# A change to a kernel

A Trainium2 kernel in Tile for eight cores. Each change is traced through the code before it is run; then its result is given, and at the end why.

## The inputs

From the reference program:

~~~python
D_MODEL = 1024
BATCH = 1
SEQ = 128
DEPTH = 2
DEC_BATCH = 1
DEC_SEQ = 512
PAST_LEN = 128
GRID_W = 64
POOL_WINDOWS = (2, 4, 8, 16)
POOL_GROUPS = 4
POOL_CH = D_MODEL // 16
POOL_WIDTH = POOL_GROUPS * POOL_CH
FNET_HEADS = 4
FNET_CH = D_MODEL // 16
FNET_WIDTH = FNET_HEADS * FNET_CH
ATTN_HEADS = 4
QK_DIM = D_MODEL // 16
V_DIM = 2 * QK_DIM
Q_WIDTH = ATTN_HEADS * 2 * QK_DIM
ATTN_WIDTH = ATTN_HEADS * V_DIM
IN_WIDTH = POOL_WIDTH + FNET_WIDTH + 2 * Q_WIDTH + ATTN_WIDTH
MIX_WIDTH = POOL_WIDTH + FNET_WIDTH + ATTN_WIDTH
IN_SPLITS = (POOL_WIDTH, POOL_WIDTH + FNET_WIDTH, POOL_WIDTH + FNET_WIDTH + Q_WIDTH, POOL_WIDTH + FNET_WIDTH + 2 * Q_WIDTH)
D_FF = 2816
N_MOD = 9
ROPE_BASE = 10000.0
ROPE_AXIS_DIM = QK_DIM // 2
Q_BLOCK = 128
ATTN_SCALE = QK_DIM ** -0.5
EPS = 1e-6
kernel_name = 'hybrid_pool_fourier_diffattn_prefix_step'
_drawn_inputs = setup_float32
def setup_float32(seed: int = 0) -> dict:
    key = jax.random.key(0)
    ks = jax.random.split(key, 25)
    def nrm(i, shape, s):
        return jax.random.normal(ks[i], shape, jnp.float32) * s
    return {
        'x_prompt': nrm(0, (BATCH, SEQ, D_MODEL), 1.0),
        'x_sample': nrm(1, (DEC_BATCH, DEC_SEQ, D_MODEL), 1.0),
        'cache_k': nrm(2, (DEC_BATCH, DEPTH, PAST_LEN, ATTN_HEADS, 2 * QK_DIM), 1.0),
        'cache_v': nrm(3, (DEC_BATCH, DEPTH, PAST_LEN, ATTN_HEADS, V_DIM), 1.0),
        'c': nrm(4, (DEC_BATCH, D_MODEL), 1.0),
        'c_ctx': nrm(5, (D_MODEL,), 1.0),
        'norm_g': 1.0 + nrm(6, (DEPTH, 3, D_MODEL), 0.1),
        'ada_w': nrm(7, (DEPTH, D_MODEL, N_MOD * D_MODEL), 0.5 * D_MODEL ** -0.5),
        'ada_b': nrm(8, (DEPTH, N_MOD * D_MODEL), 0.02),
        'ffn1_wi': nrm(9, (DEPTH, D_MODEL, 2 * D_FF), D_MODEL ** -0.5),
        'ffn1_wo': nrm(10, (DEPTH, D_FF, D_MODEL), D_FF ** -0.5),
        'ffn2_wi': nrm(11, (DEPTH, D_MODEL, 2 * D_FF), D_MODEL ** -0.5),
        'ffn2_wo': nrm(12, (DEPTH, D_FF, D_MODEL), D_FF ** -0.5),
        'w_in': nrm(13, (DEPTH, D_MODEL, IN_WIDTH), D_MODEL ** -0.5),
        'w_out': nrm(14, (DEPTH, MIX_WIDTH, D_MODEL), MIX_WIDTH ** -0.5),
        'q_norm_g': 1.0 + nrm(15, (DEPTH, QK_DIM), 0.1),
        'k_norm_g': 1.0 + nrm(16, (DEPTH, QK_DIM), 0.1),
        'lam_q1': nrm(17, (DEPTH, QK_DIM), 0.1),
        'lam_k1': nrm(18, (DEPTH, QK_DIM), 0.1),
        'lam_q2': nrm(19, (DEPTH, QK_DIM), 0.1),
        'lam_k2': nrm(20, (DEPTH, QK_DIM), 0.1),
        'attn_out_g': 1.0 + nrm(21, (DEPTH, V_DIM), 0.1),
        'pool_w': nrm(22, (DEPTH, POOL_GROUPS, POOL_CH, POOL_CH), POOL_CH ** -0.5),
        'pool_scale': 1.0 + nrm(23, (DEPTH, POOL_WIDTH), 0.1),
        'fnet_w': nrm(24, (DEPTH, FNET_HEADS, FNET_CH, FNET_CH), FNET_CH ** -0.5),
    }
def setup_float32(seed=0):
    import zlib
    import numpy as np
    out = dict(_drawn_inputs(seed))
    spreads = {}
    factors = {'q_norm_g': 5.733,
     'lam_q1': 8.0,
     'lam_k1': 7.757,
     'lam_q2': 2.868,
     'lam_k2': 8.0,
     'attn_out_g': 2.683,
     'pool_scale': 2.994}
    for name, (base, spread) in spreads.items():
        noise = np.random.default_rng([zlib.crc32(name.encode()), seed]).standard_normal(out[name].shape)
        drawn = base * np.exp(spread * noise) if base else spread * noise
        out[name] = jnp.asarray(drawn.astype(out[name].dtype))
    for name, factor in factors.items():
        out[name] = (out[name] * factor).astype(out[name].dtype)
    return out
def setup_inputs():
    return {k: jnp.asarray(v).astype(jnp.bfloat16) for k, v in setup_float32(0).items()}
~~~

## The kernel

This version passes the check below. Parts that the changes do not touch are left out, as marked.

~~~python
import math
import numpy as np
import ml_dtypes
import concourse.bass as bass
from concourse import mybir
from concourse.kernels.custom_comms.mesh import tile_mesh_allgather_device, tile_mesh_alltoall_device
BF = mybir.dt.bfloat16
F32 = mybir.dt.float32
ALU = mybir.AluOpType
ACTF = mybir.ActivationFunctionType
AX = mybir.AxisListType
GROUPS = [list(range(8))]
# ... lines 13 to 16 left out
EPS = 1e-6
SCALE = 64 ** -0.5
LAM_INIT = [0.8 - 0.6 * math.exp(-0.3 * l) for l in range(2)]
P_, S0, S1 = 0, 1, 2
STREAMS = [(512, 128, 1, 0), (0, 256, 2, 1), (256, 256, 2, 1)]
FT = [(0, 128), (128, 128), (256, 96)]
# ... lines 23 to 39 left out
def _tables():
# ... lines 41 to 68 left out
    for r in range(8):
        for L in (512, 128):
            if r < 4:
                m1, m2 = pool(L, (2, 4, 8, 16)[r]), np.zeros((L, L))
            else:
                m1, m2 = dft(L)
# ... lines 75 to 93 left out
    return dict(cos=_bf(cos), sin=_bf(sin), rotT=_bf(rot.T), big=_bf(big), small=_bf(small), ac=_bf(ac),
                mask=mask, sel=sel, blk=_bf(blk), ident=_bf(np.eye(128)))
def kernel(tc, ins, outs):
    nc = tc.nc
    V, S, P, T, SY = nc.vector, nc.scalar, nc.gpsimd, nc.tensor, nc.sync
# ... lines 99 to 102 left out
    with ExitStack() as es:
        wp = es.enter_context(tc.sbuf_pool(name="wp", bufs=1))
        ap = es.enter_context(tc.sbuf_pool(name="ap", bufs=2))
        pz = es.enter_context(tc.psum_pool(name="pz", bufs=2))
        py = es.enter_context(tc.psum_pool(name="py", bufs=2))
        pm = es.enter_context(tc.psum_pool(name="pm", bufs=2))
        es.enter_context(tc.manual_schedule(engines={ET.PE, ET.Activation, ET.DVE, ET.SP, ET.Pool}))
        def wt(shape, name, dt=BF):
            return wp.tile(shape, dt, name=name)
        def at(shape, name, dt=BF, bufs=None):
            return ap.tile(shape, dt, name=name) if bufs is None else ap.tile(shape, dt, name=name, bufs=bufs)
        def zt():
            return pz.tile([128, 2, 512], F32, name="zt")
        def yt(shape=(128, 512), dt=F32):
            return py.tile(list(shape), dt, name="yt")
        def mt(shape=(128, 512), dt=F32):
            return pm.tile(list(shape), dt, name="mt")
        def bcast(dst, src, pattern, stream):
            tile_mesh_allgather_device(tc, dst, src, pattern, replica_groups=GROUPS, stream=stream)
        last = [None]
        def mm(*a, **k):
            last[0] = T.matmul(*a, **k)
        def load(out, in_, gate=None):
            d = SY.dma_start(out=out, in_=in_)
            g = last[0] if gate is None else gate
            if g is not None and gate is not False:
# ... lines 129 to 134 stand in the diff
        adas = [[None] * 3 for _ in range(2)]
        def load_ada(l, g, gate=None):
            a, b = ADA[g]
            adas[l][g] = wp.tile([128, (b - a) * 128], BF, name=f"ada{g}")
            load(adas[l][g][:], ins["ada_w"][l, :, a * 128:b * 128], gate)
        load_ada(0, 0, False)
        ident = wt([128, 128], "ident")
        load(ident[:], con["ident"][:, :], False)
        xs_raw = wt([128, 4, 128], "xs_raw")
        xp_raw = wt([128, 128], "xp_raw")
        vec_raw = wt([12, 128], "vec_raw")
        load(xp_raw[:], ins["x_prompt"][0, :, :], False)
        load(vec_raw[0:6, :], ins["norm_g"][:, :, :].rearrange("l s f -> (l s) f"), False)
        adab_raw = [wt([72, 128], f"adab_raw{l}") for l in range(2)]
        load(adab_raw[0][:], ins["ada_b"][0, :].rearrange("(g p) -> g p", p=128), False)
        load(xs_raw[:], ins["x_sample"][0, :, :].rearrange("(t p) f -> p t f", p=128), False)
        wi, wo = {}, {}
        def load_wi(l, which, j, gate=None):
            if j == 0:
                wi[l, which] = wt([128, 8, 2, FC], f"wi{which}")
            src = ins[f"ffn{which}_wi"]
            load(wi[l, which][:, :, j, :], src[l, :, bass.ds(pid * FC + j * FF, FC)].rearrange("(k p) f -> p k f", p=128),
                 gate)
        def load_wo(l, which, gate=None):
            o = wt([128, 3, D], f"wo{which}")
            so = ins[f"ffn{which}_wo"]
            load(o[:, 0:2, :], so[l, 0:256, :].rearrange("(k p) f -> p k f", p=128), gate)
            load(o[0:96, 2, :], so[l, 256:352, :], gate)
            wo[l, which] = o
        load_wi(0, 1, 0, False)
        ones = wt([128, 1], "ones")
        V.memset(ones[:], 1.0)
        neghalf = wt([128, 16], "neghalf", F32)
        V.memset(neghalf[:], -0.5)
        cond = wt([128, 2], "cond")
        S.activation(cond[:], cond_raw[:], ACTF.Silu)
        mods = [wt([128, 72, 2], f"mods{l}", F32) for l in range(2)]
        ownm = [wt([128, 9, 2], f"ownm{l}", F32) for l in range(2)]
        gmod = [wt([128, 3, 2], f"gmod{l}", F32) for l in range(2)]
        adab = [wt([128, 72], f"adab{l}", F32) for l in range(2)]
        vec = wt([128, 12], "vec", F32)
        adrc = {}
        def ada_mm(l, g):
            a, b = ADA[g]
            n = (b - a) * 2
            ps = mt((128, n))
            for i in range(b - a):
                mm(ps[:, 2 * i:2 * i + 2], adas[l][g][:, i * 128:(i + 1) * 128], cond[:], start=True, stop=True)
            part = at([128, n], f"adpart{g}", F32, bufs=1)
            r = V.tensor_copy(part[:], ps[:])
            rc = at([128, 8, n], f"adrecv{g}", F32, bufs=1)
            bcast(rc[:], part[:], "R p f -> S p R f", "ada")
            adrc[l, g] = rc
            return r
        def ada_post(l, g):
            a, b = ADA[g]
            rc = adrc[l, g]
            mv = mods[l][:, a:b, :]
            r = V.tensor_reduce(mv.rearrange("p g c -> p (g c)"), rc[:].rearrange("p r f -> p f r"), axis=AX.X, op=ALU.add)
            V.tensor_tensor(mv, mv, adab[l][:, a:b].unsqueeze(2).to_broadcast([128, b - a, 2]), op=ALU.add)
            m0, m1 = a // 8, b // 8
            V.tensor_copy(ownm[l][:, m0:m1, :].unsqueeze(2),
                          mv.rearrange("p (m k) c -> p m k c", k=8)[:, :, bass.ds(pid, 1), :])
            for s in range(3):
                if m0 <= 3 * s + 1 < m1:
                    V.scalar_tensor_tensor(gmod[l][:, s, :], ownm[l][:, 3 * s + 1, :], 1.0,
                                           vec[:, 3 * l + s:3 * l + s + 1].to_broadcast([128, 2]), op0=ALU.add, op1=ALU.mult)
                if s != 1 and m0 <= 3 * s + 2 < m1:
                    V.tensor_scalar(ownm[l][:, 3 * s + 2, 0:1], ownm[l][:, 3 * s + 2, 0:1], 0.25, None, op0=ALU.mult)
                    V.tensor_scalar(ownm[l][:, 3 * s + 2, 1:2], ownm[l][:, 3 * s + 2, 1:2], 0.5, None, op0=ALU.mult)
            return r
        xT = wt([128, 640], "xT", F32)
        HO = [2, 0, 0]
        hT = [wt([128, 8, HO[i] + n + 2 * t], f"hT{i}") for i, (_, n, t, _c) in enumerate(STREAMS)]
        yrecv = [wt([128, 8, n], f"yrecv{i}") for i, (_, n, t, _c) in enumerate(STREAMS)]
        msgs, sqs = [None] * 3, [None] * 3
        def norm_sq(ci):
            c0, n, t, c = STREAMS[ci]
            msgs[ci] = at([128, n + 2 * t], f"msg{ci}", bufs=1)
            sqs[ci] = at([128, n], f"sq{ci}", bufs=1)
            S.activation(sqs[ci][:], xT[:, c0:c0 + n], ACTF.Square)
        def norm_msg(l, s, ci):
            c0, n, t, c = STREAMS[ci]
            return V.tensor_scalar(msgs[ci][:, 0:n], xT[:, c0:c0 + n], gmod[l][:, s, c:c + 1], None, op0=ALU.mult)
        def norm_ss(ci):
            c0, n, t, c = STREAMS[ci]
            ps = mt((128, t))
            for i in range(t):
                mm(ps[:, i:i + 1], sqs[ci][:, i * 128:(i + 1) * 128], ones[:], start=True, stop=True)
            hl = msgs[ci][:, n:n + 2 * t].rearrange("p (t j) -> p t j", j=2)
            V.tensor_copy(hl[:, :, 0], ps[:])
            V.tensor_tensor(hl[:, :, 1], ps[:], hl[:, :, 0], op=ALU.subtract)
        def norm_send(l, s, ci):
            if ci == P_:
                V.tensor_copy(hT[P_][:, :, 0:2], mods[l][:, 24 * s:24 * s + 8, :])
            bcast(hT[ci][:, :, HO[ci]:], msgs[ci][:], "R p f -> S p R f", f"h{ci}")
        def norm_a(l, s, ci):
            norm_sq(ci)
            norm_msg(l, s, ci)
# ... lines 234 to 247 stand in the diff
            rb = at([128, t], f"rb{ci}")
            V.tensor_copy(rb[:], rs[:])
            ps = mt((128, n))
            for i in range(t):
                mm(ps[:, i * 128:(i + 1) * 128], rb[:, i:i + 1].to_broadcast([128, 128]), ident[:], start=True, stop=True)
            rT = at([128, width], f"rT{ci}", bufs=1)
# ... lines 254 to 270 stand in the diff
                g = at([128, n], f"g{ci}_{f}", bufs=1)
                if pr:
                    u = at([128, n], "gu", bufs=1)
                    V.tensor_scalar(u[0:fm], tt[0:fm, 0, :], cb[0:fm, f, 0, c:c + 1], None, op0=ALU.add)
                    th = at([128, n], "gth")
                    S.activation(th[0:fm], u[0:fm], ACTF.Tanh, scale=0.5)
                    v = at([128, n], "gv")
                    V.scalar_tensor_tensor(v[0:fm], tt[0:fm, 1, :], cb[0:fm, f, 1, c:c + 1], u[0:fm], op0=ALU.add, op1=ALU.mult)
                    def fin_():
                        V.scalar_tensor_tensor(g[0:fm], th[0:fm], 1.0, v[0:fm], op0=ALU.add, op1=ALU.mult)
                else:
                    sl = at([128, n], f"sl{ci}")
                    S.activation(sl[0:fm], tt[0:fm, 0, :], ACTF.Silu, bias=cb[0:fm, f, 0, c:c + 1])
                    def fin_():
                        V.scalar_tensor_tensor(g[0:fm], tt[0:fm, 1, :], cb[0:fm, f, 1, c:c + 1], sl[0:fm], op0=ALU.add,
# ... lines 286 to 334 stand in the diff
        def residual(l, s, ci, y):
            c0, n, t, c = STREAMS[ci]
            dst = fin[ci][:] if l == 1 and s == 2 else xT[:, c0:c0 + n]
            V.scalar_tensor_tensor(dst, y, ownm[l][:, 3 * s + 2, c:c + 1], xT[:, c0:c0 + n], op0=ALU.mult, op1=ALU.add)
        def recv(l, s, ci):
            c0, n, t, c = STREAMS[ci]
            r = yrecv[ci]
            V.tensor_tensor(r[:, 0:4, :], r[:, 0:4, :], r[:, 4:8, :], op=ALU.add)
            V.tensor_tensor(r[:, 0:2, :], r[:, 0:2, :], r[:, 2:4, :], op=ALU.add)
            u1 = at([128, n], f"u1_{ci}", F32, bufs=1)
            V.tensor_tensor(u1[:], r[:, 0, :], r[:, 1, :], op=ALU.add)
            residual(l, s, ci, u1[:])
        def final(ci):
            c0, n, t, c = STREAMS[ci]
            tm = at([128, t, 128], f"tm{ci}", bufs=1)
            ps = mt((128, t, 128), BF)
            for i in range(t):
                T.transpose(ps[:, i, :], fin[ci][:, i * 128:(i + 1) * 128], ident[:])
            V.tensor_copy(tm[:], ps[:])
            full = ap.tile([128, t, 8, 128], BF, name=f"full{ci}", tag=f"snd{ci}", bufs=1)
            bcast(full[:], tm[:], "R p t f -> S p t R f", f"h{ci}")
            fv = full[:].rearrange("p t r f -> p t (r f)")
            if ci == P_:
# ... lines 358 to 361 left out
        def load_win(l):
            a = wt([128, 8, 2, 128], "wqk_")
            b = wt([128, 8, 192], "wvu_")
            win = ins["w_in"]
            def cols(first, n, scale, sh=0):
                base = ((pid >> 1) & 3) * scale + first if sh else pid * scale + first
                return win[l, :, bass.ds(base, n)].rearrange("(k p) f -> p k f", p=128)
            load(a[:, :, 1, :], cols(1024, 128, 128, 1))
            load(a[:, :, 0, :], cols(512, 128, 128, 1))
            load(b[:, :, 0:128], cols(1536, 128, 128, 1))
            load(b[:, :, 128:192], cols(0, 64, 64))
            wqk[l], wvu[l] = a, b
        def load_small(l):
            kraw[l] = wt([128, 128], "kraw_")
            vraw[l] = wt([128, 128], "vraw_")
            load(kraw[l][:], ins["cache_k"][0, l, :, 0, :])
            load(vraw[l][:], ins["cache_v"][0, l, :, 0, :])
# ... lines 379 to 381 left out
            load(polw[l][:], ins["pool_w"][l, bass.ds(pid & 3, 1), :, :].rearrange("o c d -> (o c) d"))
            load(fnew[l][:], ins["fnet_w"][l, bass.ds(pid & 3, 1), :, :].rearrange("o c d -> (o c) d"))
            load(pscl[l][:], ins["pool_scale"][l, bass.ds((pid & 3) * 64, 64)].rearrange("(p o) -> p o", o=1))
        def load_wout(l):
# ... lines 386 to 401 left out
        def load_tabs():
            load(rotT[:], con["rotT"][:, :])
            load(blk[:], con["blk"][:, :])
            load(ac[:], own("ac"))
            load(mask[:], own("mask"))
            load(sel[:], own("sel"))
            load(small[:], own("small"))
        def load_lam():
# ... lines 410 to 414 left out
        def prep_lam_a():
# ... lines 416 to 418 left out
        def prep_lam_b():
# ... lines 420 to 426 left out
        def prep_sin():
# ... lines 428 to 431 left out
        def prep_mix(l):
            kT = wt([128, 640], "kT_")
            vv = wt([128, 5, 192], "vv_")
            tp = mt((128, 128), BF)
# ... lines 436 to 449 left out
            sc = wt([64, 1], "sc_", F32)
# ... lines 451 to 456 left out
        def prep_cos(l):
# ... lines 458 to 462 left out
        def prep_cvu(l):
# ... lines 464 to 473 left out
        def mix_in(l, ci):
# ... lines 475 to 477 left out
            pr = ci == P_
            off = HO[ci]
            rs, _ = rstd_a(ci)
# ... lines 481 to 498 left out
            rT = rstd_b(ci, rs, w)
# ... lines 500 to 513 left out
            z2 = yt((128, t, 192))
# ... lines 515 to 517 left out
            nt = t + 1
# ... lines 519 to 525 left out
            for i in range(t):
                dst = mc["vP"][:] if pr else mc["vv"][:, 1 + (ci - 1) * 2 + i, :]
# ... lines 528 to 530 left out
            for i in range(nt):
                for a in range(2):
                    mm(px[a * 64:a * 64 + 64, i * 128:(i + 1) * 128], rr[:, i, a:a + 1].to_broadcast([128, 64]), ident[:],
                       start=True, stop=True)
            qn = at([128, w], "hn_qn")
            V.scalar_tensor_tensor(qn[:, 0:n], tq[:, 0:n], cb[:, 0, c:c + 1], px[:, 0:n], op0=ALU.add, op1=ALU.mult)
            V.scalar_tensor_tensor(qn[:, n:w], tq[:, n:w], cb[:, 1, c:c + 1], px[:, n:w], op0=ALU.add, op1=ALU.mult)
            if pr:
                V.tensor_scalar(mc["kP"][:], qn[:, 0:n], mc["kg"], None, op0=ALU.mult)
                V.tensor_scalar(mc["q"][:, 256:320], qn[:, bass.ds(half * 64 + 128, 64)], mc["qg"][:], None, op0=ALU.mult)
                yield
                return
            yield
            rp = mt((128, w))
            mm(rp[:, 0:n], mc["rk"][:], qn[:, 0:n], start=True, stop=True)
            mm(rp[:, n:w], mc["rq"][:], qn[:, n:w], start=True, stop=True)
            m1 = at([128, w], "hn_m1", bufs=1)
            V.tensor_tensor(m1[:], qn[:], coskq[:, ci - 1, :], op=ALU.mult)
            m2 = at([128, w], "hn_m2", bufs=1)
            V.tensor_tensor(m2[:], rp[:], sinkq[:, ci - 1, :], op=ALU.mult)
            k0 = 128 + (ci - 1) * 256
            V.tensor_tensor(mc["kT"][:, k0:k0 + 256], m1[:, 0:n], m2[:, 0:n], op=ALU.add)
            q0 = (ci - 1) * 128
            V.tensor_tensor(mc["q"][:, q0:q0 + 128], m1[:, n:w], m2[:, n:w], op=ALU.add)
            yield
        urecv = wt([64, 8, 640], "urecv")
        orecv = wt([128, 8, 320], "orecv")
        def umix(l, pr):
            mc = mixc[l]
            n = 128 if pr else 512
            ps = yt()
            for j in range(2):
                if pr:
                    mm(ps[j * 64:j * 64 + 64, 0:128], mc["vP"][:, 128:192], small[:, j * 128:(j + 1) * 128], start=True,
                       stop=True)
                else:
                    for i in range(4):
                        mm(ps[j * 64:j * 64 + 64, :], mc["vv"][:, 1 + i, 128:192], big[:, i, j * 512:(j + 1) * 512],
                           start=i == 0, stop=i == 3)
            st = at([128, n], f"ust{n}", bufs=1)
            S.activation(st[:], ps[:, 0:n], ACTF.Copy)
            yield
            ps = yt()
            mm(ps[0:64, 0:n], mc["ast"][:], st[:], start=True, stop=True)
            um = at([64, n], f"um{n}", bufs=1)
            S.activation(um[:], ps[0:64, 0:n], ACTF.Copy, scale=mc["sc"][:])
            bcast(urecv[:, :, 512:640] if pr else urecv[:, :, 0:512], um[:], "R p f -> S p R f", "mu")
            yield
        def attend(l, q0, m, pr):
            mc = mixc[l]
            kT, q = mc["kP"] if pr else mc["kT"], mc["q"]
            nk = 128 if pr else 640
# ... lines 583 to 612 stand in the diff
                v = mc["vP"][:, 0:128] if pr else mc["vv"][:, i, 0:128]
                mm(po[0:m, 0:128], wT[:, i * m:(i + 1) * m], v, start=i == 0, stop=i == nt - 1)
# ... lines 615 to 622 stand in the diff
            on = at([128, 128], f"on{tag}")
            V.tensor_scalar(on[0:m], po[0:m, 0:128], rr[0:m], None, op0=ALU.mult)
            yield
            tp = mt((128, 128), BF)
            T.transpose(tp[:, 0:m], on[0:m, :], ident[0:m, 0:m])
            om = at([128, m], f"om{tag}")
            V.tensor_scalar(om[:], tp[:, 0:m], mc["og"][:], None, op0=ALU.mult)
            bcast(orecv[:, :, q0:q0 + m], om[:], "R p f -> S p R f", "mo")
            yield
        def newcache(l):
            mc = mixc[l]
            tp = mt((128, 128), BF)
            T.transpose(tp[:], mc["kP"][:], ident[:])
            kv = at([128, 128], "kv", bufs=1)
            V.tensor_scalar(kv[:], tp[:], sel[:, 0:1], None, op0=ALU.mult)
            V.scalar_tensor_tensor(kv[:], mc["vP"][:, 0:128], sel[:, 1:2], kv[:], op0=ALU.mult, op1=ALU.add)
            kr = wt([128, 8, 128], f"kvrecv{l}")
            bcast(kr[:], kv[:], "R p f -> S p R f", "kv")
            return kr
        def store_cache(l, kr):
            v = kr[:].rearrange("p (h s) f -> p h s f", s=2)
            SY.dma_start(out=outs[2][0, l, :, :, :], in_=v[:, :, 0, :])
            SY.dma_start(out=outs[3][0, l, :, :, :], in_=v[:, :, 1, :])
        def mix_out(l, ci):
            c0, n, t, c = STREAMS[ci]
# ... lines 648 to 658 stand in the diff
                    f()
        def nx(g):
# ... lines 661 to 700 stand in the diff
            V.tensor_copy(vec[:, 6:12], tp[:, 6:12])
            tp = mt((128, 72), BF)
            T.transpose(tp[:], adab_raw[1][:], ident[0:72, 0:72])
            V.tensor_copy(adab[1][:], tp[:])
        def load_rope():
            load(cosT[:], con["cos"][:, :])
# ... lines 707 to 764 stand in the diff
            next(us)
# ... lines 766 to 823 stand in the diff
~~~

## The check

Each version is built for the chip and then run in the instruction-level simulator with its race detector on. The run must end, and the outputs must be finite and agree with the reference within bounds. A version can fail by a data race, a semaphore race, a deadlock, NaN or inf, wrong values, a read of memory that it has not written, or a refusal by the build. The simulator fills memory that was never written with NaN and refuses most reads of bytes that still belong to an earlier tile. Tile gives a tile its slot at its first write; tiles of one tag take their slots in the order in which the code first writes them, while other ready work may be reordered; a deadlock over slots is found when the kernel is built.

## Change 1, to the kernel above

~~~diff
--- before.py
+++ after.py
@@ -129,6 +129,9 @@
                 tc.add_manual_dep(d.ins, g.ins.name,
                                   mybir.DependencyInfo(mybir.DependencyClass.Sync, mybir.DependencyReason.DATA),
                                   reason="load order")
+        warm = wt([128, 1], "warm")
+        V.memset(warm[:], 0.0)
+        S.activation(warm[:], warm[:], ACTF.Silu)
         cond_raw = wt([128, 2], "cond_raw")
         S.dma_start(out=cond_raw[:, 0:1], in_=ins["c_ctx"][:].rearrange("(p o) -> p o", o=1))
         S.dma_start(out=cond_raw[:, 1:2], in_=ins["c"][:, :].rearrange("o p -> p o"))
@@ -234,14 +237,26 @@
         def norm_b(l, s, ci):
             norm_ss(ci)
             norm_send(l, s, ci)
-        def rstd_a(ci):
+        def newton(out, x, shape):
+            I32 = mybir.dt.int32
+            sh, a = at(shape, "nw_s", I32), at(shape, "nw_a", F32)
+            V.tensor_scalar(sh[:], x[:].bitcast(I32), 1, None, op0=ALU.logical_shift_right)
+            V.tensor_scalar(out[:].bitcast(I32), sh[:], -1, 0x5F3759DF, op0=ALU.mult, op1=ALU.add)
+            for _ in range(2):
+                V.scalar_tensor_tensor(a[:], out[:], -0.5, out[:], op0=ALU.mult, op1=ALU.mult)
+                V.tensor_tensor(a[:], a[:], x[:], op=ALU.mult)
+                V.scalar_tensor_tensor(out[:], a[:], 1.5, out[:], op0=ALU.add, op1=ALU.mult)
+        def rstd_a(ci, dve=False):
             _, n, t, _c = STREAMS[ci]
             ss = at([128, t], f"ss{ci}", F32)
             r = V.tensor_reduce(ss[:], hT[ci][:, :, HO[ci] + n:].rearrange("p r (t j) -> p t r j", j=2), axis=AX.XY,
                                 op=ALU.add)
             V.tensor_scalar(ss[:], ss[:], 1.0 / D, EPS, op0=ALU.mult, op1=ALU.add)
             rs = at([128, t], f"rs{ci}", F32)
-            P.tensor_tensor(rs[:], ss[:], neghalf[:, 0:t], op=ALU.pow)
+            if dve:
+                newton(rs, ss, [128, t])
+            else:
+                P.tensor_tensor(rs[:], ss[:], neghalf[:, 0:t], op=ALU.pow)
             return rs, r
         def rstd_b(ci, rs, width):
             _, n, t, _c = STREAMS[ci]
@@ -254,17 +269,17 @@
             S.activation(rT[:, 0:n], ps[:], ACTF.Copy)
             return rT
         cbs = {}
-        def ffn(l, s, ci):
+        def ffn(l, s, ci, first=False):
             c0, n, t, c = STREAMS[ci]
             which = 1 if s == 0 else 2
-            w, o = wi[l, which], wo[l, which]
+            w = wi[l, which]
             h = hT[ci]
             pr = ci == P_
             off = HO[ci]
             if pr:
                 cbs[l, s] = wt([128, 3, 2, 2], f"cb{which}", F32)
             cb = cbs[l, s]
-            rs, _ = rstd_a(ci)
+            rs, _ = rstd_a(ci, first)
             rT = None
             gs, pend = [], []
             def gate(f, fm, tt):
@@ -286,49 +301,82 @@
                                                op1=ALU.mult)
                 gs.append(g)
                 pend.append(fin_)
-            for f, (f0, fm) in enumerate(FT):
-                z = zt()
-                for j in range(2):
-                    for k in range(8):
-                        mm(z[0:fm, j, 0:off + n], w[:, k, j, f0:f0 + fm], h[:, k, 0:off + n], start=k == 0, stop=k == 7)
-                if f == 0:
-                    rT = rstd_b(ci, rs, n)
+            def wi_mm(z, j, f):
+                f0, fm = FT[f]
+                for k in range(8):
+                    mm(z[0:fm, j, 0:off + n], w[:, k, j, f0:f0 + fm], h[:, k, 0:off + n], start=k == 0, stop=k == 7)
+            def consume(f, z):
+                f0, fm = FT[f]
+                if f:
+                    pend[f - 1]()
                 if pr:
                     V.tensor_copy(cb[0:fm, f, :, :], z[0:fm, :, 0:2])
                 tt = at([128, 2, n], f"tt{ci}")
                 V.tensor_tensor(tt[0:fm], z[0:fm, :, off:off + n], rT[0:fm, 0:n].unsqueeze(1).to_broadcast([fm, 2, n]),
                                 op=ALU.mult)
                 gate(f, fm, tt)
-                if f:
-                    pend[f - 1]()
-                if f < 2:
-                    yield
+            if first:
+                z = zt()
+                zs = [z[:, :, f * 130:(f + 1) * 130] for f in range(3)]
+                for j in range(2):
+                    for f in range(3):
+                        wi_mm(zs[f], j, f)
+                    if j == 0:
+                        rT = rstd_b(ci, rs, n)
+                        yield
+                for f in range(3):
+                    consume(f, zs[f])
+                yield
+            elif pr:
+                z0 = zt()
+                for j in range(2):
+                    wi_mm(z0, j, 0)
+                yield
+                z1 = zt()
+                for j in range(2):
+                    wi_mm(z1, j, 1)
+                rT = rstd_b(ci, rs, n)
+                consume(0, z0)
+                consume(1, z1)
+                yield
+                z2 = zt()
+                for j in range(2):
+                    wi_mm(z2, j, 2)
+                consume(2, z2)
+            else:
+                for f in range(3):
+                    z = zt()
+                    for j in range(2):
+                        wi_mm(z, j, f)
+                    if f == 0:
+                        rT = rstd_b(ci, rs, n)
+                    consume(f, z)
+                    if f < 2:
+                        yield
             pend[2]()
             yield
             snd = ap.tile([128, 8, n], BF, name=f"snd{ci}", tag=f"snd{ci}", bufs=1)
             nd = 512 // n
-            pair = [yt(), yt()]
-            def yb(dst, d, fs, i):
-                for f in fs:
-                    f0, fm = FT[f]
-                    mm(dst, o[0:fm, f, d * 128:(d + 1) * 128], gs[f][0:fm, :], start=f == 0 and i == 0,
-                       stop=f == 2 and i == nd - 1)
+            banks = [yt()[:], yt()[:]]
+            if not pr:
+                z = zt()
+                banks += [z[:, 0, :], z[:, 1, :]]
+            def yb(b, fs):
+                for i in range(nd):
+                    d = b * nd + i
+                    for f in fs:
+                        f0, fm = FT[f]
+                        mm(banks[b][:, i * n:(i + 1) * n], wo[l, which][0:fm, f, d * 128:(d + 1) * 128], gs[f][0:fm, :],
+                           start=f == 0 and i == 0, stop=f == 2 and i == nd - 1)
+            for b in range(len(banks)):
+                yb(b, (0, 1))
+            yield
+            for b in range(len(banks)):
+                yb(b, (2,))
             for b in range(2):
-                for i in range(nd):
-                    yb(pair[b][:, i * n:(i + 1) * n], b * nd + i, (0, 1), i)
-            for b in range(2):
-                for i in range(nd):
-                    yb(pair[b][:, i * n:(i + 1) * n], b * nd + i, (2,), i)
-                S.activation(snd[:, b * nd:(b + 1) * nd, :].rearrange("p d f -> p (d f)"), pair[b][:], ACTF.Copy)
-            yield
-            if nd < 4:
-                z = zt()
-                for b in range(2):
-                    for i in range(nd):
-                        yb(z[:, b, i * n:(i + 1) * n], (2 + b) * nd + i, (0, 1, 2), i)
-                    S.activation(snd[:, (2 + b) * nd:(3 + b) * nd, :].rearrange("p d f -> p (d f)"), z[:, b, :], ACTF.Copy)
-                    if b == 0:
-                        yield
+                S.activation(snd[:, b * nd:(b + 1) * nd, :].rearrange("p d f -> p (d f)"), banks[b], ACTF.Copy)
+            if not pr:
+                V.tensor_copy(snd[:, 4:8, :].rearrange("p d f -> p (d f)"), z[:].rearrange("p a b -> p (a b)"))
             tile_mesh_alltoall_device(tc, yrecv[ci][:], snd[:], "R p S f -> S p R f", replica_groups=GROUPS, stream=f"h{ci}")
             yield
         fin = [wt([128, n], f"fin{i}") for i, (_, n, t, _c) in enumerate(STREAMS)]
@@ -583,30 +631,38 @@
             nt = nk // 128
             tag = "p" if pr else "s"
             prs, sums = [], at([128, 2], f"sums{tag}", F32)
-            scs = []
             for c in range(2):
                 sc = zt()[:].rearrange("p a b -> p (a b)")
                 for a in range(0, nk, 512):
                     b = min(a + 512, nk)
                     mm(sc[0:m, a:b], q[c * 64:c * 64 + 64, q0:q0 + m], kT[c * 64:c * 64 + 64, a:b], start=True, stop=True)
-                scs.append(sc)
-            for c in range(2):
                 mx = at([128, 1], f"mx{tag}{c}", F32)
-                V.tensor_reduce(mx[0:m], scs[c][0:m, 0:nk], axis=AX.X, op=ALU.max, negate=True)
+                V.tensor_reduce(mx[0:m], sc[0:m, 0:nk], axis=AX.X, op=ALU.max, negate=True)
                 pb = at([128, nk], f"pr{tag}{c}")
-                S.activation(pb[0:m], scs[c][0:m, 0:nk], ACTF.Exp, bias=mx[0:m], accum_out=sums[0:m, c:c + 1])
+                S.activation(pb[0:m], sc[0:m, 0:nk], ACTF.Exp, bias=mx[0:m], accum_out=sums[0:m, c:c + 1])
                 prs.append(pb)
-            yield
+                yield
             k = at([128, 1], f"kf{tag}", F32)
             V.reciprocal(k[0:m], sums[0:m, 1:2])
             V.scalar_tensor_tensor(k[0:m], k[0:m], neglam[0:m, l:l + 1], sums[0:m, 0:1], op0=ALU.mult, op1=ALU.mult)
-            w = at([128, nk], f"w{tag}")
-            V.scalar_tensor_tensor(w[0:m], prs[1][0:m], k[0:m], prs[0][0:m], op0=ALU.mult, op1=ALU.add)
-            wps = mt((128, nt * m), BF)
+            dg = at([128, 2, 128], f"dg{tag}")
+            kd = at([128, 128], f"kd{tag}", F32, bufs=1)
+            V.tensor_scalar(kd[0:m, 0:m], ident[0:m, 0:m], k[0:m], None, op0=ALU.mult)
+            V.tensor_copy(dg[0:m, 0, 0:m], kd[0:m, 0:m])
+            V.tensor_tensor(dg[0:m, 1, 0:m], kd[0:m, 0:m], dg[0:m, 0, 0:m], op=ALU.subtract)
+            s2 = at([128, 1], f"s2{tag}", F32)
+            V.scalar_tensor_tensor(s2[0:m], sums[0:m, 0:1], EPS, sums[0:m, 0:1], op0=ALU.mult, op1=ALU.mult)
+            yield
+            wps = zt()[:].rearrange("p a b -> p (a b)")
             for i in range(nt):
-                T.transpose(wps[:, i * m:(i + 1) * m], w[0:m, i * 128:(i + 1) * 128], ident[0:m, 0:m])
+                for j in range(3):
+                    mm(wps[:, i * m:(i + 1) * m], prs[min(j, 1)][0:m, i * 128:(i + 1) * 128],
+                       ident[0:m, 0:m] if j == 0 else dg[0:m, j - 1, 0:m], start=j == 0, stop=j == 2)
             wT = at([128, nt * m], f"wT{tag}")
-            S.activation(wT[:], wps[:], ACTF.Copy)
+            if q0 == 0:
+                V.tensor_copy(wT[:], wps[:, 0:nt * m])
+            else:
+                S.activation(wT[:], wps[:, 0:nt * m], ACTF.Copy)
             yield
             po = yt()
             for i in range(nt):
@@ -615,8 +671,7 @@
             osq = at([128, 128], f"osq{tag}")
             ss = at([128, 1], f"oss{tag}", F32)
             S.activation(osq[0:m], po[0:m, 0:128], ACTF.Square, accum_out=ss[0:m])
-            s2 = at([128, 1], f"s2{tag}", F32)
-            V.scalar_tensor_tensor(s2[0:m], sums[0:m, 0:1], EPS, sums[0:m, 0:1], op0=ALU.mult, op1=ALU.mult)
+            yield
             V.scalar_tensor_tensor(ss[0:m], ss[0:m], 1.0 / 128, s2[0:m], op0=ALU.mult, op1=ALU.add)
             rr = at([128, 1], f"orr{tag}", F32)
             P.tensor_tensor(rr[0:m], ss[0:m], neghalf[0:m, 0:1], op=ALU.pow)
@@ -648,11 +703,13 @@
             y = yt()
             for r in range(8):
                 mm(y[:, 0:n], wuo[l][:, r, :], urecv[:, r, c0:c0 + n], start=r == 0, stop=False)
+            yield
             q0 = {P_: 256, S0: 0, S1: 128}[ci]
             for h in range(4):
                 mm(y[:, 0:n].rearrange("p (s j) -> p s j", s=2), woo[l][:, h, :], orecv[:, 2 * h:2 * h + 2, q0:q0 + n // 2],
                    start=False, stop=h == 3)
             residual(l, 1, ci, y[:, 0:n])
+            yield
         def drive(gen, hooks):
             for i, _ in enumerate(gen):
                 for f in hooks.get(i, ()):
@@ -661,40 +718,44 @@
             return lambda: next(g, None)
         def L(f, *a):
             return lambda: f(*a)
-        for t in range(5):
-            t = (t + 4) % 5
+        def run(g):
+            for _ in g:
+                pass
+        def xpose(t):
             tp = mt((128, 128), BF)
             T.transpose(tp[:], xs_raw[:, t, :] if t < 4 else xp_raw[:], ident[:])
             V.tensor_copy(xT[:, t * 128:(t + 1) * 128], tp[:])
-            if t == 4:
-                norm_sq(P_)
-                tp = mt((128, 6), BF)
-                T.transpose(tp[:], vec_raw[0:6, :], ident[0:6, 0:6])
-                V.tensor_copy(vec[:, 0:6], tp[:])
-                g0 = ada_mm(0, 0)
-                norm_ss(P_)
-                tp = mt((128, 72), BF)
-                T.transpose(tp[:], adab_raw[0][:], ident[0:72, 0:72])
-                V.tensor_copy(adab[0][:], tp[:])
-        load_wi(0, 1, 1, g0)
+        xpose(4)
+        tp = mt((128, 6), BF)
+        T.transpose(tp[:], vec_raw[0:6, :], ident[0:6, 0:6])
+        V.tensor_copy(vec[:, 0:6], tp[:])
+        tp = mt((128, 72), BF)
+        T.transpose(tp[:], adab_raw[0][:], ident[0:72, 0:72])
+        V.tensor_copy(adab[0][:], tp[:])
+        norm_sq(P_)
+        g0 = ada_mm(0, 0)
+        load_wi(0, 1, 0, g0)
+        norm_ss(P_)
+        for t in range(4):
+            xpose(t)
         norm_sq(S0)
         norm_sq(S1)
+        ada_post(0, 0)
+        g1 = norm_msg(0, 0, P_)
+        norm_send(0, 0, P_)
+        load_wi(0, 1, 1, g1)
+        norm_msg(0, 0, S0)
         norm_ss(S0)
+        norm_send(0, 0, S0)
+        norm_msg(0, 0, S1)
         norm_ss(S1)
-        g1 = ada_post(0, 0)
-        load_wo(0, 1, g1)
-        norm_msg(0, 0, P_)
-        norm_send(0, 0, P_)
-        norm_msg(0, 0, S0)
-        norm_send(0, 0, S0)
-        g2 = norm_msg(0, 0, S1)
         norm_send(0, 0, S1)
-        load_ada(0, 1, g2)
-        for j, nm in enumerate(("q_norm_g", "k_norm_g")):
-            for hlf in range(2):
-                load(vec_raw[6 + 2 * j:8 + 2 * j, hlf * 64:hlf * 64 + 64], ins[nm][:, :], g2)
-        load(vec_raw[10:12, :], ins["attn_out_g"][:, :], g2)
-        load(adab_raw[1][:], ins["ada_b"][1, :].rearrange("(g p) -> g p", p=128), g2)
+        def load_vecs():
+            for j, nm in enumerate(("q_norm_g", "k_norm_g")):
+                for hlf in range(2):
+                    load(vec_raw[6 + 2 * j:8 + 2 * j, hlf * 64:hlf * 64 + 64], ins[nm][:, :])
+            load(vec_raw[10:12, :], ins["attn_out_g"][:, :])
+            load(adab_raw[1][:], ins["ada_b"][1, :].rearrange("(g p) -> g p", p=128))
         def prep_vec():
             tp = mt((128, 12), BF)
             T.transpose(tp[:], vec_raw[:], ident[0:12, 0:12])
@@ -707,58 +768,68 @@
             load(sinT[:], con["sin"][:, :])
         def load_big():
             load(big[:], own("big"))
-        drive(ffn(0, 0, P_), {3: [load_tabs]})
+        f0 = ffn(0, 0, P_, True)
+        next(f0)
+        load_wo(0, 1)
+        next(f0)
+        load_ada(0, 1)
+        run(f0)
+        load_vecs()
+        load_tabs()
         drive(ffn(0, 0, S0), {
-            0: [L(load_win, 0)],
-            1: [L(ada_mm, 0, 1), L(load_small, 0)],
-            2: [load_rope, load_lam, L(load_ada, 0, 2)],
-            3: [L(ada_post, 0, 1), L(recv, 0, 0, P_), L(norm_a, 0, 1, P_), load_big],
-            4: [L(norm_b, 0, 1, P_), L(load_wout, 0)],
-            5: [prep_vec, L(prep_mix, 0), prep_sin, L(prep_cos, 0), L(prep_cvu, 0)],
+            0: [L(ada_mm, 0, 1), L(load_win, 0)],
+            1: [L(ada_post, 0, 1), L(recv, 0, 0, P_), L(norm_a, 0, 1, P_), L(load_small, 0), load_rope],
+            2: [L(norm_b, 0, 1, P_), load_lam, load_big, prep_vec],
+            3: [L(load_ada, 0, 2), L(load_wout, 0)],
+            4: [L(prep_mix, 0), prep_sin, L(prep_cos, 0), L(prep_cvu, 0)],
         })
         for l in range(2):
             mp = mix_in(l, P_)
             up = umix(l, True)
             apn = attend(l, 256, 64, True)
             hooks = {
-                0: [],
-                1: [L(recv, l, 0, S0), L(norm_a, l, 1, S0)],
-                2: [L(norm_b, l, 1, S0), nx(mp), nx(mp)],
-                3: [nx(mp), nx(up)],
-                4: [nx(mp), nx(up), nx(apn)],
-                5: [nx(apn)],
+                0: [L(recv, l, 0, S0), L(norm_a, l, 1, S0), nx(mp)],
+                1: [nx(mp)],
+                2: [L(norm_b, l, 1, S0), nx(mp), nx(up), nx(mp)],
+                3: [nx(up), nx(apn), nx(apn)],
+                4: [nx(apn)],
             }
             if l == 0:
-                hooks[0] += [L(ada_mm, 0, 2), L(load_wi, 0, 2, 0)]
-                hooks[1] += [L(load_wi, 0, 2, 1), prep_lam_a]
+                hooks[0] += [L(load_wi, 0, 2, 0)]
+                hooks[1] += [L(ada_mm, 0, 2), L(load_wi, 0, 2, 1), prep_lam_a]
                 hooks[2] += [L(load_wo, 0, 2), L(ada_post, 0, 2)]
+                hooks[3].insert(0, prep_lam_b)
                 hooks[3] += [L(load_ada, 1, 0)]
-                hooks[4].insert(0, prep_lam_b)
             drive(ffn(l, 0, S1), hooks)
-            next(apn, None)
             m0 = mix_in(l, S0)
             next(m0)
-            if l == 0:
-                load_wi(1, 1, 0)
+            next(apn)
+            next(m0)
+            next(apn)
+            next(apn)
+            next(m0)
             next(apn, None)
-            next(m0)
-            mix_out(l, P_)
-            norm_a(l, 2, P_)
-            next(m0)
-            norm_b(l, 2, P_)
+            mo = mix_out(l, P_)
+            next(mo)
             recv(l, 0, S1)
             norm_a(l, 1, S1)
             next(m0)
+            next(mo)
+            norm_a(l, 2, P_)
+            norm_b(l, 1, S1)
+            norm_b(l, 2, P_)
             kr = newcache(l)
-            hk = {0: [L(norm_b, l, 1, S1)]}
             if l == 0:
-                hk[2] = [L(load_wi, 1, 1, 1)]
-                hk[1] = [L(ada_mm, 1, 0)]
+                load_wi(1, 1, 0)
+                ada_mm(1, 0)
+            hk = {}
+            if l == 0:
+                hk[1] = [L(load_wi, 1, 1, 1)]
+                hk[2] = [L(ada_post, 1, 0)]
             drive(ffn(l, 2, P_), hk)
             m1 = mix_in(l, S1)
             next(m1)
             if l == 0:
-                ada_post(1, 0)
                 load_wo(1, 1)
             next(m1)
             us = umix(l, False)
@@ -766,58 +837,67 @@
             recv(l, 2, P_)
             if l == 0:
                 norm_a(1, 0, P_)
-                next(m1)
+            next(m1)
+            next(us)
+            next(m1)
+            a0, a1 = attend(l, 0, 128, False), attend(l, 128, 128, False)
+            next(a0)
+            next(a0)
+            if l == 0:
                 norm_b(1, 0, P_)
             else:
-                next(m1)
                 final(P_)
-            next(m1)
-            next(us)
-            store_cache(l, kr)
-            a0, a1 = attend(l, 0, 128, False), attend(l, 128, 128, False)
+            next(a1)
+            next(a0)
+            next(a1)
             next(a0)
             next(a0)
             next(a1)
             next(a0)
             next(a1)
             next(a0)
-            next(a1)
+            store_cache(l, kr)
+            x0, x1 = mix_out(l, S0), mix_out(l, S1)
+            hk = {0: [nx(a1)], 1: [nx(a1), nx(a1), nx(x0)]}
+            tail = [nx(x0), L(norm_a, l, 2, S0), L(norm_b, l, 2, S0), nx(x1), nx(x1), L(norm_a, l, 2, S1),
+                    L(norm_b, l, 2, S1)]
             if l == 0:
-                drive(ffn(1, 0, P_), {1: [nx(a1)]})
-            next(a1, None)
-            mix_out(l, S0)
-            norm_a(l, 2, S0)
-            norm_b(l, 2, S0)
-            mix_out(l, S1)
-            norm_a(l, 2, S1)
-            norm_b(l, 2, S1)
+                drive(ffn(1, 0, P_), {0: [nx(a1)], 1: [nx(a1), nx(a1), nx(x0)], 2: tail[:2], 3: tail[2:3]})
+                tail = tail[3:]
+            else:
+                next(a1)
+                next(a1)
+                next(x0)
+            for f in tail:
+                f()
             if l == 0:
                 drive(ffn(0, 2, S0), {
-                    0: [L(load_ada, 1, 1), L(load_win, 1)],
-                    1: [L(recv, 1, 0, P_)] if False else [],
-                    2: [L(load_ada, 1, 2), L(load_small, 1), L(load_wout, 1)],
+                    0: [L(recv, 1, 0, P_), L(load_ada, 1, 1), L(load_win, 1)],
+                    1: [L(load_ada, 1, 2), L(load_small, 1)],
+                    2: [L(load_wout, 1)],
                     3: [L(ada_mm, 1, 1)],
                     4: [],
-                    5: [L(ada_post, 1, 1), L(ada_mm, 1, 2)],
                 })
                 drive(ffn(0, 2, S1), {
-                    0: [L(recv, 1, 0, P_), L(norm_a, 1, 1, P_)],
-                    1: [L(norm_b, 1, 1, P_), L(recv, 0, 2, S0), L(norm_a, 1, 0, S0)],
-                    2: [L(norm_b, 1, 0, S0), L(ada_post, 1, 2)],
-                    4: [L(prep_mix, 1), L(prep_cos, 1)],
-                    5: [L(prep_cvu, 1)],
+                    0: [L(ada_post, 1, 1), L(recv, 0, 2, S0), L(norm_a, 1, 0, S0)],
+                    1: [L(norm_a, 1, 1, P_)],
+                    2: [L(norm_b, 1, 0, S0), L(norm_b, 1, 1, P_)],
+                    3: [L(ada_mm, 1, 2)],
+                    4: [],
                 })
                 load_wi(1, 2, 0)
                 drive(ffn(1, 0, S0), {
-                    0: [L(load_wi, 1, 2, 1)],
-                    1: [L(recv, 0, 2, S1), L(norm_a, 1, 0, S1)],
+                    0: [L(recv, 0, 2, S1), L(norm_a, 1, 0, S1), L(load_wi, 1, 2, 1)],
+                    1: [L(ada_post, 1, 2)],
                     2: [L(norm_b, 1, 0, S1), L(load_wo, 1, 2)],
+                    3: [L(prep_mix, 1)],
+                    4: [L(prep_cos, 1), L(prep_cvu, 1)],
                 })
             else:
                 drive(ffn(1, 2, S0), {})
                 drive(ffn(1, 2, S1), {
-                    1: [L(recv, 1, 2, S0)],
-                    2: [L(final, S0)],
+                    0: [L(recv, 1, 2, S0)],
+                    1: [L(final, S0)],
                 })
                 recv(1, 2, S1)
                 final(S1)
~~~

### Trace

1. The diff in order.
   - `warm`: a [128,1] bf16 tile, a DVE memset, and one ACT Silu in place.
   - `newton`: DVE tiles `nw_s` (int32) and `nw_a` (fp32). `rstd_a(ci, dve)` picks it or the Pool `pow`.
   - `ffn(..., first)`: three bodies with new yields. `wo` is read late. Two `yt` banks, plus one `zt` off the prompt stream, now stay open across a yield.
   - `attend`: one `zt` per half with a yield each, a matmul against `ident` and `dg` in place of the combine and transposes, new tags `dg`, `kd`, and `wps` moved from `mt` to `zt`.
   - `mix_out`: becomes a generator holding one `yt`.
   - Driver: loads, `ada_*`, `recv`, `norm_*`, `umix` and `attend` steps move between hooks.

2. `warm`. The memset writes the tile before ACT reads it, and Tile orders the two engines. The in-place Silu of a [128,1] tile is legal. Closed by `V.memset(warm[:], 0.0)`.

3. `newton`. Is the integer constant safe? The first op is a logical shift on raw bits. The second multiplies by -1 and adds 0x5F3759DF. The Trainium skill's VectorE page says integers are computed in fp32, exact only below 2^24, so the seed is rounded at about 1e9, by tens of units in the low bits. That is about 1e-5 relative in a seed already off by a few percent. Two Newton steps give roughly 5e-6. The value stays under 2^31 and `x` is positive by `EPS`. No numeric fault follows.

4. `first` body. `zs[f]` takes columns f*130 to f*130+129, at most 390 of 512, in bank j. Does a later `start` damage an earlier group? For j=0 the groups f=0,1,2 run one after another, each with k=0..7 complete before the next. `start` clears bits over the bank and not data, and no finished group accumulates again. Quadrants do not matter, since finished data stay. `consume` reads after both halves are issued. Closed by `start=k == 0, stop=k == 7` inside `wi_mm`.

5. `wi` and `wo` for layer 0. The earlier `load_wi(0, 1, 0, False)` still stands, and `load_wi(0, 1, 0, g0)` makes another `wi1` tile in the same slot. `wi[0,1]` is rebound before `load_wi(0, 1, 1, g1)`, so both halves reach the tile that `ffn` takes. The first load is only wasted. `wo[l, which]` is looked up at `yb`, after `load_wo(0, 1)`, which follows the first `next(f0)`. No missing name.

6. `yb` arithmetic. For n=128, nd=4: in bank b, i=0, f=0 has `start`. Later i with f=0 meet clear bits and overwrite. f=1 adds. After the yield, f=2 adds and the last i stops. For n=256, nd=2 gives four banks, d=0..7. The DVE copy of `z` has one PSUM input of 1024 columns into `snd[:, 4:8, :]`, which is 4*256=1024. Values are right.

7. Which hook index finds these banks open? In the stream-1 body the yields are: i=0 after f=0, i=1 after f=1, i=2 after `pend[2]()`, i=3 after the `yb(b, (0, 1))` loop, and i=4 after the all-to-all. So at i=3 both `banks = [yt()[:], yt()[:]]` are written, and their last writers `yb(b, (2,))` and the ACT copies come later in the code. The pool is `py`, `bufs=2`, and every `yt()` uses the name "yt". No third `yt` can get a slot until one of these is copied out.

8. Hooks at i=3, one drive at a time. `ffn(0,0,S0)`: loads only. `ffn(l,2,P_)`: none. `ffn(1,0,P_)`: `norm_b`, which uses `mt`. `ffn(0,2,S0)` and `ffn(0,2,S1)`: `ada_mm`, which uses `mt`. `ffn(1,0,S0)`: `prep_mix(1)`, partly left out; its printed tile is an `mt`. `ffn(l,0,S1)`: `3: [nx(up), nx(apn), nx(apn)]`, with `prep_lam_b` in front for l=0.

9. Does that `nx(up)` reach a `yt`? `up = umix(l, True)` is first advanced at hook 2, running its first `ps = yt()` through `S.activation(st[:], ...)` to the first yield. That slot is returned before `yb` begins. The advance at hook 3 runs `ps = yt()` and `mm(ps[0:64, 0:n], mc["ast"][:], st[:], ...)`. This is a first write to a third `yt` with both slots open.

10. Can the order break the cycle? For the two `yt` banks and the `umix` tile, the PE order emitted is: `yb(0,(0,1))`, `yb(1,(0,1))`, the `umix` matmul, then `yb(0,(2,))`, `yb(1,(2,))`. The `umix` matmul needs a slot. A slot is returned after `S.activation(snd[...], banks[b], ACTF.Copy)`, which needs `yb(b,(2,))`, which stands behind the `umix` matmul on PE. `tc.manual_schedule(engines={ET.PE, ...})` names PE and the other four engines, and the hooks place work by hand, so program order on PE is the plain reading. Under it the wait is circular. If PE work were free to pass the blocked matmul, the f=2 matmuls could go first and the cycle would open; that is the remaining doubt. In the code before, this resumption came after the copies of `pair` had been issued, so the question did not arise.

11. `zt` in the same hook. `ffn` holds one of two slots. `attend` takes the other for c=0, and c=1 waits only for the DVE maximum and ACT exponential of c=0, neither needing a later PE instruction. Closed by `S.activation(pb[0:m], sc[0:m, 0:nk], ACTF.Exp, ...)` preceding the next `zt`.

12. `attend` mixing. `wps` slices i=0..3 fill bank 0 and i=4 fills bank 1 for m=128, with each group of three matmuls finished before the next starts. `dg` halves are written from `kd` over [0:m, 0:m], the region read. `s2` is written before its later use. Values hold.

13. `mix_out` keeps one `yt` across its yield. Between the two advances of `mo`, `next(m0)` takes an `mt` and no `yt`. For `x0` in `ffn(1,0,P_)`, the second advance is at hook 2, before `banks` are taken. No cycle there.

14. `recv(1, 0, P_)` moves to hook 0 of `ffn(0,2,S0)`, ahead of `ada_post(1, 1)`. It reads `ownm[1][:, 2, ...]`, chunk 2, modulation columns 16 to 23. Whether group 0 covers them depends on `ADA`, which is left out. If it does not, this is a read of unwritten bytes; it would be met later than step 10 and cannot be decided here.

15. Ranking: the third `yt` in `ffn(0,0,S1)` hook 3 comes first, recurs for l=1, and follows from printed lines given program order on PE. The `ownm` read is only possible. The forecast is a slot deadlock, found while the kernel is built, with the doubt resting on how strictly PE order is kept.

Verdict before the run: it deadlocks (chance of passing: 24 in 100).

### Result

The version deadlocked.

~~~text
concourse.bass_interp.DeadlockException: Deadlock detected!
Tile yt_956 (needed by I-957, InstMatmult from kernel.py::124) is waiting for a slot of tag 'yt' (without tag= or offset=, a tile's tag is its name) of pool 'py' (bufs=2); all of that tag's slots are held by yt_934, yt_935.
If the tiles on a line above must be live at the same time, raise bufs= for their tag or give some of them another tag.
Core 0, ins I-959, InstActivation from kernel.py::624 deadlocked waiting for instruction I-957, InstMatmult from kernel.py::124 to complete in instruction I-959
Core 0, ins I-965, InstRemoteDMABroadcastHostgenTriggerAnt from custom_comms/mesh.py::144 deadlocked waiting for instruction I-959, InstActivation from kernel.py::624 to complete in instruction I-965
Core 0, ins I-966, InstRemoteWaitInc from custom_comms/mesh.py::156 deadlocked waiting for instruction I-965, InstRemoteDMABroadcastHostgenTriggerAnt from custom_comms/mesh.py::144 to complete in instruction I-966
Core 0, ins I-969, InstMatmult from kernel.py::124 deadlocked waiting for instruction I-957, InstMatmult from kernel.py::124 to start in instruction I-969
Core 0, ins I-971, InstTensorReduce from kernel.py::640 deadlocked waiting for instruction I-969, InstMatmult from kernel.py::124 to complete in instruction I-971
Core 0, ins I-973, InstActivation from kernel.py::642 deadlocked waiting for instruction I-971, InstTensorReduce from kernel.py::640 to complete in instruction I-973
Core 0, ins I-973, InstActivation from kernel.py::642 deadlocked waiting for instruction I-959, InstActivation from kernel.py::624 to start in instruction I-973
Core 0, ins I-975, InstMatmult from kernel.py::124 deadlocked waiting for instruction I-969, InstMatmult from kernel.py::124 to start in instruction I-975
Core 0, ins I-977, InstTensorReduce from kernel.py::640 deadlocked waiting for instruction I-975, InstMatmult from kernel.py::124 to complete in instruction I-977
Core 0, ins I-977, InstTensorReduce from kernel.py::640 d
~~~

## Trying a fix

Steps 9 and 10 found it: yt_956 is the `umix` tile for I-957; yt_934 and yt_935 are the banks. Hook 2 precedes them. The l=1 branch also lacks `a1`'s seventh advance, and step 14's `recv` likely precedes its gate. The message is cut.

~~~diff
--- before.py
+++ after.py
@@ -791,6 +791,6 @@
                 0: [L(recv, l, 0, S0), L(norm_a, l, 1, S0), nx(mp)],
                 1: [nx(mp)],
-                2: [L(norm_b, l, 1, S0), nx(mp), nx(up), nx(mp)],
-                3: [nx(up), nx(apn), nx(apn)],
+                2: [L(norm_b, l, 1, S0), nx(mp), nx(up), nx(mp), nx(up)],
+                3: [nx(apn), nx(apn)],
                 4: [nx(apn)],
             }
@@ -868,4 +868,5 @@
                 next(a1)
                 next(a1)
+                next(a1)
                 next(x0)
             for f in tail:
@@ -873,5 +874,5 @@
             if l == 0:
                 drive(ffn(0, 2, S0), {
-                    0: [L(recv, 1, 0, P_), L(load_ada, 1, 1), L(load_win, 1)],
+                    0: [L(load_ada, 1, 1), L(load_win, 1)],
                     1: [L(load_ada, 1, 2), L(load_small, 1)],
                     2: [L(load_wout, 1)],
@@ -880,5 +881,5 @@
                 })
                 drive(ffn(0, 2, S1), {
-                    0: [L(ada_post, 1, 1), L(recv, 0, 2, S0), L(norm_a, 1, 0, S0)],
+                    0: [L(ada_post, 1, 1), L(recv, 1, 0, P_), L(recv, 0, 2, S0), L(norm_a, 1, 0, S0)],
                     1: [L(norm_a, 1, 1, P_)],
                     2: [L(norm_b, 1, 0, S0), L(norm_b, 1, 1, P_)],
~~~

At hook 2 no bank is written yet, so both `umix` tiles come and go before `yb`. `attend` yields seven times; with l=1 `a1` now reaches its broadcast. `recv(1, 0, P_)` follows `ada_post(1, 1)` and still precedes `norm_a(1, 1, P_)`. Left-out lines remain the risk: `prep_mix(1)` at hook 3 would block if it used a `yt`, and the remote ordering has not been shown by a run. Chance of passing: 77 in 100.

The patched version passed the check.

The pass confirms that with both `nx(up)` at hook 2 the build ends, the values agree and no race is reported; the patched version was not run on a chip. The patch cures the slot cycle by placing the second `umix` half before the banks are written. Hook 4, after the bank copies, would avoid this cycle as well, but it was not tried. The seventh `next(a1)` follows from printed yields; the `recv` move guesses at the left-out `ADA`. Neither was run alone.

## Why change 1 failed

The deciding rule, a slot held until release and PE kept in code order, comes from the message and `tc.manual_schedule(engines={ET.PE, ...})`. Before the change, hook 3 ran after both ACT copies of `pair` had been issued, so the slots could come free. A second rule: a generator's remaining steps run only if something advances it. For l=1, without the added `next(a1)`, `bcast(orecv[:, :, q0:q0 + m], om[:], ...)` of `a1` is never issued, and `mix_out(1, S1)` would read layer 0's columns of `orecv`. That is a separate fault, not the cause of this deadlock.

On a chip. The build stops while the instructions are being ordered, so no program exists and nothing reaches a chip.

The trace in hindsight. Steps 7, 9 and 10 decided it: the yield count, the second `umix` advance, and the PE order. The doubt in step 10 about PE passing a blocked matmul is settled by the message. Step 14 rested on the left-out `ADA`; the patched version moves `recv(1, 0, P_)` behind `ada_post(1, 1)`, so it lacks that possible hazard, which was not run on its own. The trace missed another count: `attend` has seven yields, yet for l=1 `a1` is advanced 4 + 2 = 6 times. The patched version adds the seventh, also not run on its own.

To carry over. When a generator gains or moves a yield while it holds slots of a tag, and engine order is manual, list what each hook at that yield first writes under the tag, and check that a slot is free or is released by work already issued. Recount the advances of every generator whose yields changed.
